# A change to a kernel

A Trainium2 kernel in Tile. Each change is traced through the code before it is run; then its result is given, and at the end why.

## The inputs

From the reference program:

~~~python
D_MODEL = 1024
BATCH = 1
SEQ = 512
DEPTH = 2
GLA_HEADS = 4
GLA_DK = D_MODEL // 2 // GLA_HEADS
GLA_DV = D_MODEL // GLA_HEADS
GLA_GATE_RANK = 16
GLA_TAU = 16.0
GLA_CHUNK = 64
NSA_HEADS = 16
NSA_GROUPS = 4
NSA_HPG = NSA_HEADS // NSA_GROUPS
NSA_HEAD_DIM = D_MODEL // NSA_HEADS
CMP_BLOCK = 32
CMP_STRIDE = 16
CMP_HIDDEN = 256
SLC_BLOCK = 64
SLC_TOP_N = 16
WINDOW = 512
Q_BLOCK = 128
ROPE_THETA = 500000.0
ROT_DIM = NSA_HEAD_DIM // 4
N_EXPERTS = 16
N_EXPERT_GROUPS = 4
EXPERTS_PER_GROUP = N_EXPERTS // N_EXPERT_GROUPS
TOP_K = 2
D_FF_EXPERT = D_MODEL // 4
DN_ALPHA = (2 * DEPTH) ** 0.25
DN_BETA = (8 * DEPTH) ** -0.25
LN_EPS = 1e-5
NEG = -1e30
BIG = 1e30
N_GLA_LAYERS = (DEPTH + 1) // 2
N_NSA_LAYERS = DEPTH // 2
GLA_IN = 2 * GLA_HEADS * GLA_DK + 2 * GLA_HEADS * GLA_DV + GLA_GATE_RANK
NSA_IN = NSA_HEADS * NSA_HEAD_DIM + 6 * NSA_GROUPS * NSA_HEAD_DIM + 3 * NSA_HEADS
kernel_name = 'hybrid_gla_nsa_moe_deepnorm'
_drawn_inputs = setup_inputs
def setup_inputs(seed: int = 0) -> dict:
    key = jax.random.key(seed)
    ks = jax.random.split(key, 20)
    f32 = jnp.float32
    def nrm(k, shape, scale):
        return jax.random.normal(k, shape, f32) * scale
    D = D_MODEL
    nG, nN = N_GLA_LAYERS, N_NSA_LAYERS
    cmp_in = CMP_BLOCK * NSA_HEAD_DIM
    return {
        'x': nrm(ks[0], (BATCH, SEQ, D), 1.0),
        'gla_w_in': nrm(ks[1], (nG, D, GLA_IN), D ** -0.5),
        'gla_w_gate_up': nrm(ks[2], (nG, GLA_GATE_RANK, GLA_HEADS * GLA_DK), GLA_GATE_RANK ** -0.5),
        'gla_b_gate': nrm(ks[3], (nG, GLA_HEADS * GLA_DK), 0.1),
        'gla_norm_g': 1.0 + nrm(ks[4], (nG, GLA_DV), 0.02),
        'gla_w_out': nrm(ks[5], (nG, GLA_HEADS * GLA_DV, D), DN_BETA * (GLA_HEADS * GLA_DV) ** -0.5),
        'nsa_w_in': nrm(ks[6], (nN, D, NSA_IN), D ** -0.5),
        'nsa_w_cmp_k1': nrm(ks[7], (nN, cmp_in, CMP_HIDDEN), cmp_in ** -0.5),
        'nsa_w_cmp_k2': nrm(ks[8], (nN, CMP_HIDDEN, NSA_HEAD_DIM), CMP_HIDDEN ** -0.5),
        'nsa_w_cmp_v1': nrm(ks[9], (nN, cmp_in, CMP_HIDDEN), cmp_in ** -0.5),
        'nsa_w_cmp_v2': nrm(ks[10], (nN, CMP_HIDDEN, NSA_HEAD_DIM), CMP_HIDDEN ** -0.5),
        'nsa_cmp_pe': nrm(ks[11], (nN, CMP_BLOCK, NSA_HEAD_DIM), 0.1),
        'nsa_w_out': nrm(ks[12], (nN, NSA_HEADS * NSA_HEAD_DIM, D), DN_BETA * (NSA_HEADS * NSA_HEAD_DIM) ** -0.5),
        'moe_w_router': nrm(ks[13], (D, N_EXPERTS), D ** -0.5),
        'moe_b_router': nrm(ks[14], (N_EXPERTS,), 0.01),
        'moe_w_gate': nrm(ks[15], (DEPTH, N_EXPERTS, D, D_FF_EXPERT), D ** -0.5),
        'moe_w_up': nrm(ks[16], (DEPTH, N_EXPERTS, D, D_FF_EXPERT), D ** -0.5),
        'moe_w_down': nrm(ks[17], (DEPTH, N_EXPERTS, D_FF_EXPERT, D), DN_BETA * D_FF_EXPERT ** -0.5),
        'ln_g': 1.0 + nrm(ks[18], (DEPTH, 2, D), 0.02),
        'ln_b': nrm(ks[19], (DEPTH, 2, D), 0.02),
    }
def setup_inputs(seed=0):
    import zlib
    import numpy as np
    out = dict(_drawn_inputs(seed))
    spreads = {}
    factors = {'gla_norm_g': 4.232, 'nsa_cmp_pe': 5.331}
    for name, (base, spread) in spreads.items():
        noise = np.random.default_rng([zlib.crc32(name.encode()), seed]).standard_normal(out[name].shape)
        drawn = base * np.exp(spread * noise) if base else spread * noise
        out[name] = __import__('jax').numpy.asarray(drawn.astype(out[name].dtype))
    for name, factor in factors.items():
        out[name] = (out[name] * factor).astype(out[name].dtype)
    return out
~~~

## The kernel

This version passes the check below. Parts that the changes do not touch are left out, as marked.

~~~python
import math
from contextlib import ExitStack, contextmanager
import concourse.bass as bass
import concourse.tile as tile
from concourse import mybir
from concourse._compat import with_exitstack
from concourse.masks import make_identity
F32 = mybir.dt.float32
F16 = mybir.dt.float16
BF16 = mybir.dt.bfloat16
I32 = mybir.dt.int32
U8 = mybir.dt.uint8
AF = mybir.ActivationFunctionType
OP = mybir.AluOpType
AX = mybir.AxisListType
P = 128
D = 1024
KT = 8
NT = 4
S = 512
WS = 64.0
IWS = 1.0 / WS
ALPHA = 4 ** 0.25
EPS = 1e-5
NE = 16
CAP = 96
SLOTS = NE * CAP
GTOP = 16.0
PUMPS = (5, 5, 5, 5, 5, 5, 5, 5, 5, 5, 5, 5, 5, 8, 5, 4, 5, 5, 5, 5)
HI_BY = 'daeeee'
LO_BY = 'pdp'
OUT_POOL = (0, 1), (1, 1), (2, 1)
PRELUDE = ("r0 r1 o0 t2 r2 oa s2 ob rt rs c0 r3 t3 s3 c1 xb",
           "r0 r1 xa o0 t2 oa s2 r2 rt ob rs c0 r3 t3 s3 c1 xb")
ATTN_FILL = {3: (9, 11, 11, 14), 2: (17, 18, 19, 23), 1: (25, 28, 33), 0: (32,)}
AHEAD = 2
HOT_BY = "ddp"
UNIT_BY = "dddppppppp"
NSA_FIRST = (4, 6, 8, 0)
OTT = 1
REST_AT = (0, 2, 3, 4)
CMP_AT = 4
# ... lines 43 to 49 stand in the diff
NSU = 4
NHL = dict(l=4, a=3)
RINGS = "aaallll" * 3 + "aaalllll" * 3 + "aaa", "aaallll" * 7
KEEP = 3
HS = 16.0
HINT = mybir.BranchHintType.__args__[0]
NEG = -1e30
class Trunk:
    def __init__(self, ctx, tc, a, out):
        self.ctx, self.tc, self.nc, self.a, self.out = ctx, tc, tc.nc, a, out
        pool = lambda name, bufs, **kw: ctx.enter_context(tc.tile_pool(name=name, bufs=bufs, **kw))
        self.cst = pool("cst", 1)
        self.wp = pool("wp", 1)
        self.xp = pool("xp", 1)
        self.ps = pool("ps", 8, space=bass.MemoryType.PSUM)
        self.dr = pool("dr", 1, space=bass.MemoryType.DRAM)
        self.ph, self.big, self.na2 = None, None, 0
        self.hl, self.ring, self.unit = dict(l=self.wp), False, 0
        self.queue, self.lazy = [], []
        self.consts()
    @contextmanager
    def phase(self, name, na2=0, **kw):
        old = self.ph, self.big, self.na2
        with self.tc.tile_pool(name=name, bufs=1, reuse_waits="tile", **kw) as p:
            self.ph = p
            if na2:
                self.big, self.na2 = p, na2
            yield
        self.ph, self.big, self.na2 = old
    def table_of(self, func, after=None):
        with self.behind(after):
            self.nc.scalar.activation(self.tmp([P, 1], F32, "warm", 1), self.identf[:, 0:1], func)
    def later(self, *fns):
        self.queue.extend(fns)
    def pump(self, n=None):
        for _ in range(len(self.queue)):
            self.queue.pop(0)()
        n = len(self.lazy) if n is None else min(n, len(self.lazy))
        for _ in range(n):
            self.lazy.pop(0)()
    def drain(self):
        while self.queue or self.lazy:
            self.pump()
    def const(self, shape, dt, name):
        return self.cst.tile(shape, dt, name=name, tag=name)
    def bank(self, dt=F32):
        return self.ps.tile([P, 512] if dt == F32 else [P, 1024], dt, name="bank", tag="bank")
    def xtile(self, name):
        return self.xp.tile([P, D], F32, name=name, tag="x", bufs=5)
    def A2(self, name="A2"):
        return self.big.tile([P, D], F32, name=name, tag="A2", bufs=self.na2)
    def row(self, name):
        return self.xp.tile([P, D], F32, name=name, tag="T", bufs=5)
    def xt_tile(self, name="xt"):
        return self.xp.tile([P, 2, KT, P], F16, name=name, tag="T", bufs=5)
    def tmp(self, shape, dt, tag, bufs=2):
        return self.ph.tile(shape, dt, name=tag, tag=tag, bufs=bufs)
    def consts(self):
        nc, a = self.nc, self.a
        self.identf = self.const([P, P], F32, "identf")
        make_identity(nc, self.identf)
        self.ident = self.const([P, P], F16, "ident")
        nc.vector.tensor_copy(self.ident, self.identf)
        self.small = {}
    def load_small(self, group, pool):
        src = self.a["small_" + group]
        sm = pool.tile(list(src.shape), F32, name="small_" + group, tag="small_" + group)
        self.nc.sync.dma_start(sm, src)
        o = 0
        for name, n in SMALL[group]:
            self.small[name] = sm[:, o:o + n]
            o += n
    def bcast(self, name, row, n, pool=None, tag=None):
        t = (pool or self.cst).tile([P, n], F32, name=tag or name, tag=tag or name)
        self.nc.sync.dma_start(t, bass.AP(tensor=row.tensor, offset=row.offset, ap=[[0, P], [1, n]]))
        return t
    def ln_params(self, i):
        r = []
        for n in ("lng", "lnb"):
            row = self.a[n][i:i + 1]
            t = self.xp.tile([P, D], F32, name=n, tag="ln", bufs=2)
            self.nc.sync.dma_start(t, bass.AP(tensor=row.tensor, offset=row.offset, ap=[[0, P], [1, D]]))
            r.append(t)
        return r
    def fetch(self, src, slot=None, eng=None, spare=False, cuts=1, each=None):
        if slot is None:
            slot = RINGS[self.layer][self.unit] if self.ring else "l"
            self.unit += 1
        if spare:
            st = self.wb.tile([P, 2048], F32, name="wsu", tag="wsu", bufs=NSU)
        else:
            st = self.wp.tile([P, 2048], F32, name="wst", tag="wst", bufs=NST)
        for c in range(cuts):
            if each:
                each(c)
            s = slice(c * 2048 // cuts, (c + 1) * 2048 // cuts)
            (eng or self.nc.sync).dma_start(st[:, s], src[:, s])
        return st, slot
    def split(self, unit, after=(), eng=None, each=None):
        nc = self.nc
        st, slot = unit
        hl = self.hl[slot].tile([P, 2, 2048], F16, name="wh" + slot, tag="wh" + slot, bufs=NHL[slot])
        with self.behind(*after):
            for c in range(WCH):
                if each:
                    each(c)
                s = slice(c * 2048 // WCH, (c + 1) * 2048 // WCH)
                self.hi_ins = nc.scalar.activation(hl[:, 0, s], st[:, s], AF.Copy, scale=WS)
                if eng is None:
                    nc.vector.scalar_tensor_tensor(hl[:, 1, s], st[:, s], WS, hl[:, 0, s], op0=OP.mult, op1=OP.subtract)
                else:
                    eng.tensor_scalar(st[:, s], st[:, s], WS, 1.0, op0=OP.mult, op1=OP.mult)
                    eng.tensor_sub(hl[:, 1, s], st[:, s], hl[:, 0, s])
        return hl[:, 0], hl[:, 1]
    def fetch_aside(self, src, slot="l"):
        t = self.hl["a"].tile([P, 2, 2048], F16, name="wha", tag="wha", bufs=NHL["a"])
        st = t.rearrange("p i n -> p (i n)").bitcast(F32)
        self.nc.sync.dma_start(st, src)
        return st, slot
    def load_unit(self, src, after=(), slot=None, eng=None, spare=False, cuts=1, by=None):
        return self.split(self.fetch(src, slot, eng, spare, cuts), after, by)
    def fetch_to(self, n):
        for u in range(self.fetched, min(n, 3 * NE)):
            src = self.a["moe"][self.layer, u // 3, u % 3]
            self.st[u] = self.fetch(src, spare=(u - self.base) % (NST + NSU) >= NST)
            self.fetched += 1
    def take(self, n, after=(), eng=None):
        for u in range(self.taken, min(self.taken + n, 3 * NE)):
            self.W[u // 3].append(self.split(self.st.pop(u), after, eng))
# ... lines 179 to 190 stand in the diff
        with ExitStack() as order:
            for i in ins:
                if i is not None:
                    order.enter_context(self.tc.issue_after(i.ins))
            yield
    def split_small(self, src, n, name, pool):
        nc = self.nc
        scale = WS
        hl = pool.tile([P, 2, n], F16, name=name, tag=name)
        nc.scalar.activation(hl[:, 0], src, AF.Copy, scale=scale)
        nc.vector.scalar_tensor_tensor(hl[:, 1], src, scale, hl[:, 0], op0=OP.mult, op1=OP.subtract)
        return hl
    def hilo(self, hi, lo, src):
        self.hi_ins = self.nc.scalar.activation(hi, src, AF.Copy)
        return self.nc.vector.tensor_sub(lo, src, hi)
    def mm3(self, out, terms, hi, lo):
        nc = self.nc
        n = len(terms)
        for i, (l, r) in enumerate(terms):
            nc.tensor.matmul(out, hi(l), hi(r), start=(i == 0), stop=False)
            nc.tensor.matmul(out, hi(l), lo(r), start=False, stop=False)
            nc.tensor.matmul(out, lo(l), hi(r), start=False, stop=(i == n - 1))
    def proj_stationary(self, w, c0, xT):
        nc = self.nc
        ps = self.bank()
        for k in range(KT):
            s = slice(k * 256 + c0, k * 256 + c0 + P)
            nc.tensor.matmul(ps, w[0][:, s], xT[0][:, k, :], start=(k == 0), stop=False)
            nc.tensor.matmul(ps, w[0][:, s], xT[1][:, k, :], start=False, stop=False)
            nc.tensor.matmul(ps, w[1][:, s], xT[0][:, k, :], start=False, stop=(k == KT - 1))
        return ps
    def proj_moving(self, out, w, xt):
        nc = self.nc
        for k in range(KT):
            s = slice(k * 256, (k + 1) * 256)
            nc.tensor.matmul(out, xt[0][:, k], w[0][:, s], start=(k == 0), stop=False)
            nc.tensor.matmul(out, xt[0][:, k], w[1][:, s], start=False, stop=False)
            nc.tensor.matmul(out, xt[1][:, k], w[0][:, s], start=False, stop=(k == KT - 1))
    def load_x_rows(self):
        self.x = []
        for t in range(NT):
            self.x.append(self.xtile(f"x{t}"))
            self.nc.sync.dma_start(self.x[t], self.a["x"][t * P:(t + 1) * P, :])
    def transpose_split(self, src, name):
        nc = self.nc
        xt = self.xt_tile(name)
        for half in range(2):
            ps = self.bank()
            for j in range(4):
                k = half * 4 + j
                nc.tensor.transpose(ps[:, j * P:(j + 1) * P], src[:, k * P:(k + 1) * P], self.identf)
            v = ps.rearrange("p (k t) -> p k t", k=4)
            self.split_ins = self.hilo(xt[:, 0, half * 4:half * 4 + 4], xt[:, 1, half * 4:half * 4 + 4], v)
        return [xt[:, 0], xt[:, 1]]
    def rsqrt(self, v, n, name):
        nc = self.nc
        t = self.tmp([P, 3, n], F32, "rsq" + name, 2)
        y, u = t[:, 0], t[:, 1]
        nc.vector.tensor_scalar(u.bitcast(I32), v.bitcast(I32), 1, None, op0=OP.logical_shift_right)
        nc.vector.tensor_scalar(y.bitcast(I32), u.bitcast(I32), -1.0, float(0x5F3759DF), op0=OP.mult, op1=OP.add)
        for _ in range(3):
            nc.vector.scalar_tensor_tensor(u, y, -0.5, y, op0=OP.mult, op1=OP.mult)
            nc.vector.tensor_mul(u, u, v)
            nc.vector.scalar_tensor_tensor(y, u, 1.5, y, op0=OP.add, op1=OP.mult)
        return y
    def ln_stats(self, r, half):
        self.stats_ins = self.nc.vector.bn_stats(self.bn[:, half], r[:, half * 512:half * 512 + 512])
    def layer_norm(self, r, lng, lnb):
        _, mean, z, _ = self.ln_scale()
        return self.ln_final(r, lng, lnb, mean, z)
    def ln_final(self, r, lng, lnb, mean, z):
        V = self.nc.vector
        for h in range(2):
            s = r[:, h * 512:h * 512 + 512]
            g, o = (t[:, h * 512:h * 512 + 512] for t in (lng, lnb))
            V.scalar_tensor_tensor(s, s, mean, g, op0=OP.subtract, op1=OP.mult)
            ins = V.scalar_tensor_tensor(s, s, z, o, op0=OP.mult, op1=OP.add)
        return ins
    def ln_scale(self):
        V = self.nc.vector
# ... lines 271 to 280 left out
    def finish_out(self, store):
# ... lines 282 to 291 left out
        after = None
        for pair in ((0, 1), (2, 3)):
# ... lines 294 to 308 left out
            after = V.scalar_tensor_tensor(b, mean, -1.0, z, op0=OP.mult, op1=OP.mult)
# ... lines 310 to 322 left out
    def sum_last(self, t, full=False):
        self.bns[t] = self.tmp([P, 2, 6], F32, "bn", 4)
        out = []
        for n in range(2):
# ... lines 327 to 334 left out
            out.append(ps)
# ... lines 336 to 382 left out
    def gla(self):
        nc, a = self.nc, self.a
        sm = self.small
        W = a["gla_in"]
# ... lines 387 to 396 left out
        def x_in(c):
            xs.append(self.xtile("xs"))
# ... lines 399 to 402 left out
        unit = self.fetch(W[0], cuts=WCH, each=x_in)
        for i in range(4):
            nc.sync.dma_start(wgu[32 * i:32 * i + 16, :], a["gla_gu"])
        unit2 = self.fetch(W[2])
        wq = [self.split(unit, each=x_split), None]
# ... lines 408 to 421 left out
        wq[1] = self.split(unit2)
# ... lines 423 to 442 left out
        for h in range(4):
# ... lines 444 to 446 left out
            E.append((a2[:, :S], a2[:, S:]))
            Z.append(z)
        def gates():
# ... lines 450 to 460 left out
            for h in range(4):
# ... lines 462 to 468 left out
                dec.append(d)
# ... lines 470 to 507 left out
        for h in range(4):
            if h == 2:
                wq = [self.load_unit(W[i]) for i in (1, 3)]
            q = pq[h] if h < 2 else self.proj_stationary(wq[0], (h % 2) * P, xT)
            if h == 2:
                self.queue.pop(0)()
# ... lines 514 to 519 left out
        wv = [self.load_unit(W[4 + u]) for u in range(2)]
# ... lines 521 to 540 left out
        def heads(p):
# ... lines 542 to 546 left out
            for h in range(4):
# ... lines 548 to 567 left out
                pos.append(po)
# ... lines 569 to 577 left out
        for u in range(8):
            if u + 2 < 8:
                wv.append(self.load_unit(W[6 + u]))
# ... lines 581 to 586 left out
    def gla_out(self, heads, og):
# ... lines 588 to 596 left out
        self.moe_ahead(0)
# ... lines 598 to 616 left out
        self.before = self.const([P, P], F16, "before")
        nc.vector.tensor_scalar(self.before, jp, 0.0, None, op0=OP.is_gt)
# ... lines 619 to 741 left out
    def moe(self, layer, xT, ahead=()):
# ... lines 743 to 757 left out
        def collect(e, ts):
            oh, banks = part[e]
            for half in range(2):
                if ts[0] == self.order[0]:
                    banks.append(self.bank())
# ... lines 763 to 808 left out
        for name in PRELUDE[layer].split():
            acts[name]()
        self.route_tiles(last, 1)
        self.moe_ln = self.ln_params(2 * layer + 1)
# ... lines 813 to 818 left out
        self.tc.mark_branch_hint_location(f"dense{layer}", HINT, [mybir.EngineType.PE])
        first, part_e = [], {}
        def up(e):
            wg, wu, _ = self.W[e]
            xh, oh = XH.pop(e)
# ... lines 824 to 846 left out
        def down(e):
            wd = self.W[e][2]
            hh, gs = part_e.pop(e)
            if e >= NE - KEEP:
                yh = self.row("yh").bitcast(F16).rearrange("p (i d) -> p i d", i=2)
                self.yh.append(yh)
# ... lines 853 to 876 left out
        for e in range(NE):
            sg_ins = up(e)
            if e == 0:
                self.take(6 - self.taken, (self.h_ins,))
                self.dense_moe(layer, xT, gm, ci)
# ... lines 882 to 884 left out
            if e == NE - 2:
                first = [self.load_unit(src, slot="l") for src in ahead]
# ... lines 887 to 891 left out
        return first
    def dense_moe(self, layer, xT, gm, ci):
        nc, tc, a = self.nc, self.tc, self.a
        load = nc.values_load(ci[0:1, 0:1], min_val=0, max_val=2 * S)
        with tc.If(load > CAP, label=f"dense{layer}"):
            dm = self.tmp([P, NT, NE], F32, "rt_dm", 1)
            nc.vector.tensor_scalar(dm, gm, IWS / HS, None, op0=OP.mult)
            with tc.For_i(0, NE, 1) as e:
                buf = self.row("dw")
                st, hl = buf[:, :512], buf[:, 512:].bitcast(F16).rearrange("p (i n) -> p i n", i=2)
                def load_piece(i, c):
                    src = a["moe"][layer, bass.ds(e, 1), i].rearrange("o p f -> (o p) f")
# ... lines 904 to 913 left out
                for i in range(2):
# ... lines 915 to 925 left out
                    gu.append(b)
# ... lines 927 to 942 left out
    def nsa_consts(self):
# ... lines 944 to 951 left out
        nc.gpsimd.affine_select(self.mq, self.mq, pattern=[[-1, P]], compare_op=OP.is_ge, fill=NEG, base=0,
# ... lines 953 to 955 left out
        nc.gpsimd.affine_select(self.cmq, self.cmq, pattern=[[P, NT], [-16, 32]], compare_op=OP.is_ge,
                                fill=NEG, base=-31, channel_multiplier=1)
        self.cmt = T([P, NT, P], "cmt")
        nc.gpsimd.memset(self.cmt, 0.0)
        for g in range(4):
            v = self.cmt[g * 32:(g + 1) * 32]
            nc.gpsimd.affine_select(v, v, pattern=[[P, NT], [1, P]], compare_op=OP.is_ge,
                                    fill=NEG, base=-31, channel_multiplier=-16)
# ... lines 964 to 979 left out
    def nsa(self, first):
# ... lines 981 to 988 left out
        n, rest = self.nsa_proj(first, PT)
# ... lines 990 to 993 left out
    def nsa_proj(self, first, PT):
# ... lines 995 to 998 left out
        W = a["nsa_in"]
# ... lines 1000 to 1047 left out
        waiting, self.kc = [], False
# ... lines 1049 to 1074 left out
        def compress2(kind):
# ... lines 1076 to 1094 left out
            def post():
# ... lines 1096 to 1100 left out
                for rest in waiting:
                    self.lazy.extend(rest)
# ... lines 1103 to 1163 left out
        def maxima(g):
# ... lines 1165 to 1200 left out
            for t in range(NT):
                for b in range(2):
                    for h1 in range(0, 4, (4, 4, 2, 2)[t]):
                        self.lazy.append(lambda t=t, b=b, h1=h1: part(t, b, h1))
            rest = cmp, fin, lambda: post(0), lambda: post(1)
            if self.kc:
                self.lazy.extend(rest)
            else:
                waiting.append(rest)
# ... lines 1210 to 1217 left out
        ws = first
# ... lines 1219 to 1252 left out
        srcs = [W[1], a["ck1"][0], a["ck1"][1], W[2], W[3], W[5], W[7], W[9], a["cv1"][0], a["cv1"][1]]
        run = [("q", 1), ("ck", 0), ("ck", 1), ("q", 2), ("q", 3), ("c", "v"), ("v", 0)]
        by = lambda i: nc.gpsimd if UNIT_BY[i] == "p" else None
        ws = [self.load_unit(srcs[i], eng=nc.gpsimd, by=by(i)) for i in range(2)]
        gates()
        for i, r in enumerate(run):
            ws.append(self.load_unit(srcs[i + 2], eng=None if i else nc.gpsimd, by=by(i + 2)))
# ... lines 1260 to 1265 left out
        ws.append(self.load_unit(srcs[9], by=by(9)))
# ... lines 1267 to 1273 left out
    def nsa_attn(self, T, pool, early, rest, kcA, kcB, vc, kA, kB, V, VF, qA, qB, gate):
# ... lines 1275 to 1278 left out
        def split(hi, lo, src, ps=None, share=False):
            i = cnt[0]
            cnt[0] += 1
            how = HI_BY[i % len(HI_BY)]
            if how == "e" and ps is not None:
                self.exp_ins = nc.scalar.activation(hi, ps, AF.Exp)
            elif how in "ea":
                nc.scalar.activation(hi, src, AF.Copy)
            else:
                nc.vector.tensor_copy(hi, src)
            if share and ps is not None and LO_BY[i % len(LO_BY)] == "p":
                nc.gpsimd.tensor_sub(lo, src, hi)
            else:
                nc.vector.tensor_sub(lo, src, hi)
        def cmp_scores(t):
# ... lines 1294 to 1296 left out
                             skip_group_check=True)
            for g in range(4):
                gs = slice(g * 32, (g + 1) * 32)
                nc.tensor.matmul(cs[gs], kcA[:, gs], qa(g, t), start=False, stop=False, skip_group_check=True,
                                 tile_position=(0, g * 32))
                nc.tensor.matmul(cs[gs], kcB[:70, gs], qb(g, t), start=False, stop=(g == 3), skip_group_check=True,
                                 tile_position=(0, g * 32))
            pc = T([P, S], "pf", F32, 3)
            nc.scalar.activation(pc, cs, AF.Exp)
            pch = T([P, 2, S], "pch", F16, 2)
            split(pch[:, 0], pch[:, 1], pc)
            return pch
        def scores(t, g, b):
            ph = self.wp.tile([P, 4, 2, S], F16, name="ph", tag="wst", bufs=NST)
            for j in range(t, -1, -1):
                st = self.bank()
                js = slice(j * P, (j + 1) * P)
                nc.tensor.matmul(st, kA[b][:, g, js], qa(g, t), start=True, stop=False)
                nc.tensor.matmul(st, kB[b][:70, g, js], qb(g, t), start=False, stop=True)
                exact = j == t < NT - 1
                pf = ph[:, j].rearrange("p i q -> p (i q)").bitcast(F32) if exact else T([P, S], "pf", F32, 3)
                self.exp_ins = nc.scalar.activation(pf, st, AF.Exp)
                if j == t:
                    v = pf.rearrange("p (h q) -> p h q", h=4)
                    nc.gpsimd.affine_select(v, v, pattern=[[0, 4], [1, P]], compare_op=OP.is_ge, fill=0.0,
                                            base=0, channel_multiplier=-1)
                if not exact:
                    split(ph[:, j, 0], ph[:, j, 1], pf, None if j == t else st, t == NT - 1)
            return ph
        def pv(t, g, b, ph):
            ob = self.bank()
            for h in range(4):
                hs = slice(h * P, (h + 1) * P)
                o0 = ob[:, h * 65:(h + 1) * 65]
                exact = t < NT - 1
                if exact:
                    pf = ph[:, t].rearrange("p i q -> p (i q)").bitcast(F32)
                    nc.tensor.matmul(o0, pf[:, hs], VF[b][t][:, g], start=True, stop=(t == 0))
                last = t if exact else t + 1
                for j in range(last):
                    nc.tensor.matmul(o0, ph[:, j, 0, hs], V[b][j][:, g, 0:65], start=(j == 0 and not exact), stop=False)
                    nc.tensor.matmul(o0[:, :64], ph[:, j, 0, hs], V[b][j][:, g, 65:129], start=False, stop=False)
                    nc.tensor.matmul(o0, ph[:, j, 1, hs], V[b][j][:, g, 0:65], start=False, stop=(j == last - 1))
            return ob
        def cmp_pv(g, pch):
            gs = slice(g * 32, (g + 1) * 32)
            ob = self.bank()
            for h in range(4):
                hs = slice(h * P, (h + 1) * P)
                o0 = ob[:, h * 65:(h + 1) * 65]
                nc.tensor.matmul(o0, pch[gs, 0, hs], vc[gs, 0:65], start=True, stop=False, tile_position=(g * 32, 0))
                nc.tensor.matmul(o0[:, :64], pch[gs, 0, hs], vc[gs, 65:129], start=False, stop=False,
                                 tile_position=(g * 32, 0))
                nc.tensor.matmul(o0, pch[gs, 1, hs], vc[gs, 0:65], start=False, stop=True, tile_position=(g * 32, 0))
            return ob
        def combine(t, g, i, ob, o, first):
            cf = T([P, 4], "ocf", F32, 4)
            den = ob[:, 64:260:65]
            if i == 0:
                nc.vector.tensor_scalar(cf, den, 1e-30, None, op0=OP.max)
                den = cf
            nc.vector.reciprocal(cf, den)
            nc.vector.tensor_mul(cf, cf, gate[:, t, g * 4:(g + 1) * 4, i])
            og = o[:, g * 256:(g + 1) * 256].rearrange("p (h d) -> p h d", h=4)
            v = ob[:, :260].rearrange("p (h d) -> p h d", h=4)[:, :, 0:64]
            cb = cf[:, :, None].to_broadcast([P, 4, 64])
            if first:
                nc.vector.tensor_mul(og, v, cb)
            else:
                tt = T([P, 4, 64], "ott", F32, OTT)
                nc.vector.tensor_mul(tt, v, cb)
                (nc.gpsimd if t else nc.vector).tensor_add(og, og, tt)
        order = [(3, g, b) for b in range(2) for g in range(4)]
        order += [(t, g, b) for t in (2, 1, 0) for g in range(4) for b in range(2)]
        pch, o, ph = {}, {}, {}
        def begin(i):
            if i < len(order):
                t, g, b = order[i]
                if g == 0 and b == 0:
                    if t < 3:
# ... lines 1377 to 1383 stand in the diff
            begin(i + 2)
            if i in REST_AT:
                for j in range(REST_AT.count(i)):
                    rest[0]()
                    rest = rest[1:]
            if t < 3 and b == 0:
                combine(t, g, 0, cmp_pv(g, pch[t]), o[t], True)
            combine(t, g, 1 + b, pv(t, g, b, ph.pop(i)), o[t], t == 3 and b == 0)
            self.pump()
            if i == REST_AT[-1]:
                self.drain()
                ph_, self.ph = self.ph, pool
                early.close()
                self.hl["a"] = self.ctx.enter_context(self.tc.tile_pool(name="wa1", bufs=1, side="right",
                                                                        reuse_waits="tile"))
                self.ph = ph_
                self.out_proj_begin([], *self.ln_params(2))
                units = [self.fetch_aside(self.a["nsa_out"][u]) for u in range(3)]
            if i in SPLIT_AT:
                by = SPLIT_BY[SPLIT_AT.index(i)]
                self.op[0].append(self.split(units.pop(0), (), nc.gpsimd if by == "p" else None))
# ... lines 1405 to 1413 stand in the diff
                for h in range(4):
                    combine(3, h, 0, cmp_pv(h, pch[3]), o[3], False)
            for f in [f for f in fill if f[0] <= i]:
# ... lines 1417 to 1423 stand in the diff
                at = ATTN_FILL[t]
                fill.append((at[0], tr))
                if t:
                    fill.append((at[1], lambda t=t: self.out_proj(t, 0)))
                    fill.append((at[2], lambda t=t: self.out_proj(t, 1, False)))
                if t > 1:
# ... lines 1430 to 1437 stand in the diff
    "base": [("wr", 128), ("pe", 16), ("rc", 64), ("rs", 64), ("cc", 16), ("cs", 16)],
    "ng": [("ng", 384)],
    "nsa": [("w2k", 128), ("w2v", 128)],
}
@with_exitstack
def trunk_kernel(ctx: ExitStack, tc: tile.TileContext, a, out, stage=99):
    nc = tc.nc
    m = Trunk(ctx, tc, a, out)
    for layer in range(2):
        if layer == 0:
            with m.phase("gla", 8):
                with m.phase("glap"):
                    g = m.gla()
                m.load_x_rows()
                m.clear_last()
                wa = tc.tile_pool(name="wa0", bufs=1, side="right", reuse_waits="tile")
                m.hl["a"] = wa.__enter__()
                with m.phase("glao"):
                    m.out_proj_begin([m.load_unit(a["gla_out"][u]) for u in range(4)], *m.ln_params(0))
                    m.gla_out(*g)
        else:
            if stage < 2:
                break
            with m.phase("nsa"):
                m.nsa(first)
        if stage >= 2 * layer + 1:
            with tc.tile_pool(name=f"wb{layer}", bufs=1, reuse_waits="tile") as m.wb, m.phase(f"moe{layer}"):
                first = m.moe(layer, m.xT, () if layer else [a["nsa_in"][u] for u in NSA_FIRST])
        if layer == 0:
            wa.__exit__(None, None, None)
    m.ph = m.cst
    def store(t, h):
        nc.sync.dma_start(out[t * P:(t + 1) * P, h * 512:h * 512 + 512], m.x[t][:, h * 512:h * 512 + 512])
    if stage not in (1, 3, 99):
        for t in range(NT):
            store(t, 0)
            store(t, 1)
        return
    m.finish_out(store)
def layout(inputs):
    import numpy as np
    f = {k: np.ascontiguousarray(np.asarray(v)) for k, v in inputs.items()}
    def units(w):
        n = w.shape[1] // 256
        return np.ascontiguousarray(w.reshape(KT, P, n, 256).transpose(2, 1, 0, 3).reshape(n, P, 2048))
    def rows(w):
        return np.ascontiguousarray(w.reshape(-1, P, w.shape[1]).transpose(1, 0, 2).reshape(P, -1))
    gw = f["gla_w_in"][0]
    nw = f["nsa_w_in"][0]
    x = f["x"][0]
    half = 8
    inv = np.power(np.float32(500000.0), -np.arange(half, dtype=np.float32) * np.float32(2.0 / 16)).astype(np.float32)
    pos = np.arange(S, dtype=np.float32)
    ang = pos[:, None] * inv[None, :]
    ce = np.tile(np.append(np.arange(31) * 16 + 31, 0), 4).astype(np.float32)
    cang = ce[:, None] * inv[None, :]
    two = lambda t, sign=1: np.concatenate([sign * t, t], axis=1)
    tk = lambda t: t.reshape(NT, P, 2 * half).transpose(1, 0, 2).reshape(P, NT * 2 * half)
    pe = f["nsa_cmp_pe"][0]
    parts = {
        "gl": rows(gw[:, 2048:2064]), "gbg": f["gla_b_gate"][0].reshape(4, P).T, "wr": rows(f["moe_w_router"]),
        "ng": rows(nw[:, 2560:2608]), "w2k": rows(f["nsa_w_cmp_k2"][0]), "w2v": rows(f["nsa_w_cmp_v2"][0]),
        "pe": pe.reshape(16, 2, 64).transpose(1, 2, 0).reshape(P, 16),
        "rc": tk(two(np.cos(ang))), "rs": tk(two(np.sin(ang), -1)),
        "cc": two(np.cos(cang)), "cs": two(np.sin(cang), -1),
    }
    small = {f"small_{g}": np.concatenate([np.asarray(parts[n], np.float32) for n, _ in v], axis=1)
             for g, v in SMALL.items()}
    c1 = lambda w: np.ascontiguousarray(w.reshape(16, P, 2, P).transpose(2, 1, 0, 3).reshape(2, P, 2048))
    wg, wu, wd = f["moe_w_gate"], f["moe_w_up"], f["moe_w_down"]
    gu = lambda w: w.reshape(2, NE, KT, P, 256).transpose(0, 1, 3, 2, 4).reshape(2, NE, P, 2048)
    dn = wd.reshape(2, NE, 2, P, D).transpose(0, 1, 3, 2, 4).reshape(2, NE, P, 2048)
    arrays = {
        "x": x, "xT": rows(np.ascontiguousarray(x.T)), **small,
        "gla_in": np.concatenate([units(gw[:, :2048]), units(gw[:, 2064:])]),
        "gla_gu": f["gla_w_gate_up"][0], "gla_ng": f["gla_norm_g"], "gla_out": units(f["gla_w_out"][0]),
        "lng": f["ln_g"].reshape(4, D), "lnb": f["ln_b"].reshape(4, D),
        "br": f["moe_b_router"].reshape(1, NE), "moe": np.stack([gu(wg), gu(wu), dn], axis=2),
        "nsa_in": units(nw[:, :2560]), "nsa_out": units(f["nsa_w_out"][0]),
        "ck1": c1(f["nsa_w_cmp_k1"][0]), "cv1": c1(f["nsa_w_cmp_v1"][0]),
# ... lines 1518 to 1530 left out
~~~

## The check

Each version is built for the chip and then run in the instruction-level simulator with its race detector on. The run must end, and the outputs must be finite and agree with the reference within bounds. A version can fail by a data race, a semaphore race, a deadlock, NaN or inf, wrong values, a read of memory that it has not written, or a refusal by the build. The simulator fills memory that was never written with NaN and refuses most reads of bytes that still belong to an earlier tile. Tile gives a tile its slot at its first write; tiles of one tag take their slots in the order in which the code first writes them, while other ready work may be reordered; a deadlock over slots is found when the kernel is built.

## Change 1, to the kernel above

~~~diff
--- before.py
+++ after.py
@@ -43,7 +43,7 @@
 SPLIT_AT = (5, 6, 8, 11)
 SPLIT_BY = 'dddd'
 STAGE_AT = 14
-AHEAD_AT = 18, 20
+AHEAD_AT = 29
 WCH = 4
 NB = 12
 NST = 3
@@ -179,12 +179,10 @@
             self.taken += 1
             if self.room:
                 self.fetch_to(self.taken + NST + NSU)
-    def moe_ahead(self, layer, first=()):
-        n = len(first)
+    def moe_ahead(self, layer, n=0):
         self.layer, self.unit, self.ring, self.room = layer, n, True, False
         self.fetched = self.taken = self.base = n
         self.W, self.st = [[] for _ in range(NE)], {}
-        self.W[0].extend(first)
         self.fetch_to(n + NST)
     @contextmanager
     def behind(self, *ins):
@@ -1377,7 +1375,7 @@
                         pch[t] = cmp_scores(t)
                     o[t] = self.row("o")
                 ph[i] = scores(t, g, b)
-        fill, moe_first = [], []
+        fill = []
         begin(0)
         begin(1)
         for i, (t, g, b) in enumerate(order):
@@ -1405,9 +1403,7 @@
                 if i == SPLIT_AT[0]:
                     units.append(self.fetch_aside(self.a["nsa_out"][3]))
             if i == STAGE_AT:
-                units = [self.fetch_aside(self.a["moe"][1, 0, u], "a") for u in range(2)]
-            if i in AHEAD_AT:
-                moe_first.append(self.split(units.pop(0)))
+                units = [self.fetch_aside(self.a["moe"][1, 0, u], "a") for u in range(3)]
             if i == CMP_AT:
                 pch[3] = cmp_scores(3)
             if i == 7:
@@ -1417,7 +1413,9 @@
                 fill.remove(f)
                 f[1]()
             if i == len(order) - 3:
-                self.moe_ahead(1, moe_first)
+                self.moe_ahead(1, len(units))
+            if i == AHEAD_AT:
+                self.W[0].append(self.split(units.pop(0)))
             if g == 3 and b == 1:
                 def tr(t=t):
                     self.oT[t] = self.transpose_split(o[t], f"oT{t}")
@@ -1430,8 +1428,10 @@
                     fill.append((at[3], lambda t=t: self.finish(t)))
         self.table_of(AF.Silu, self.exp_ins)
         for _, f in fill:
+            self.W[0].append(self.split(units.pop(0)))
             f()
             self.pump()
+        assert not units
         self.order = [3, 2, 1, 0]
 SMALL = {
     "gla": [("gl", 128), ("gbg", 4)],
~~~

### Trace

1. The diff, hunk by hunk.
 - `AHEAD_AT = 18, 20` becomes the integer 29.
 - `moe_ahead` takes a count `n` instead of the list `first`, and no longer extends `self.W[0]`. It sets `fetched`, `taken`, `base` and `unit` to `n`, and fetches up to `n + NST` through tag "wst".
 - `moe_first` is removed from `fill, moe_first = [], []`.
 - At `STAGE_AT` the staging goes from two `fetch_aside` calls to three (tag "wha", 8 KiB a tile). The two splits at i = 18 and 20 go.
 - At i = len(order) - 3, `moe_ahead(1, len(units))` is called. At i = 29 one split is appended to `self.W[0]`.
 - In the closing loop over `fill`, each turn first splits one unit. `assert not units` follows.

2. Names and types. `if i == AHEAD_AT` compares int with int, and no printed use of the old tuple form (`i in AHEAD_AT`) remains. `order` has 8 + 3·4·2 = 32 entries, so len(order) - 3 = 29, the same trip as `AHEAD_AT`. Does the append reach the old `self.W`? The code calls `moe_ahead` first, and that sets `self.W, self.st = [[] for _ in range(NE)], {}`, so the append goes into the new list. That closes the question.

3. What is `units` when `moe_ahead` reads `len(units)`? At i = 4 it holds nsa_out 0, 1, 2. `SPLIT_AT = (5, 6, 8, 11)` pops four times, and at i = 5 nsa_out 3 is appended, so it is empty after i = 11. At i = 14 it is rebound to three MoE units. No printed line pops between 14 and 29, so n = 3 and `fetched = taken = base = 3`.

4. How many splits does the closing loop make? `fill` entries run when `f[0] <= i`, with i at most 31. For t = 3 (added at i = 7) the trips are 9, 11, 11, 14. For t = 2 (added at i = 15) they are 17, 18, 19, 23. For t = 1 (added at i = 23) they are 25, 28 and 33, so 33 is left over. For t = 0 (added at i = 31) the trip is 32, also left over. Two entries remain, making two splits and, with the one at i = 29, three in all. The pops match the three units and `assert not units` holds.

5. Does W[0] come out in the right order? Units 0, 1, 2 of expert 0 are gate, up and down, popped from the front in that order. `taken` = 3 means `take` starts at u = 3, which goes to `self.W[1]`. The index arithmetic is consistent.

6. Now the slots of tag "wha". `fetch_aside` writes
 `t = self.hl["a"].tile([P, 2, 2048], F16, name="wha", tag="wha", bufs=NHL["a"])`,
 and `NHL = dict(l=4, a=3)` gives three slots. At i = 4 `self.hl["a"]` becomes pool "wa1". `split` allocates its result with
 `hl = self.hl[slot].tile([P, 2, 2048], F16, name="wh" + slot, tag="wh" + slot, bufs=NHL[slot])`.
 For slot "a" that is the same pool and the same tag, "wha". Staging and result therefore draw on the same three slots.

7. First trips by hand. At i = 4 nsa_out 0, 1, 2 take slots 0, 1, 2. `fetch_aside` defaults to slot "l", so the split at i = 5 writes tag "whl" in `wp` and needs no "wha" slot. Its reads free slot 0, and nsa_out 3 takes it. The splits at 6, 8 and 11 also write "whl" and free slots 1, 2 and 0. By code order every "wha" tile is done with once those splits have run.

8. Middle trip, i = 14, in the version before. Two tiles with slot "a" take two slots and one is free. The split at 18 writes its result into the third slot and, once done, frees the first staging slot. The split at 20 writes into that one. Two staged tiles plus one result make three, which is exactly the bufs count.

9. The same trip after the change. `range(3)` issues three `dma_start(st, src)` writes, each the first write of a "wha" tile. All three slots now belong to staging tiles for MoE units 0, 1 and 2. Who reads those tiles? Only `split`, through `st[:, s]`, and no split of them comes before i = 29.

10. At i = 29 the split of unit 0 has slot "a", from `fetch_aside(..., "a")`. Its first instruction is `nc.scalar.activation(hl[:, 0, s], st[:, s], AF.Copy, scale=WS)`, the first write of a fourth "wha" tile. It needs a slot. Could staging tile 0 have been released by then? It is read by this activation and by the `scalar_tensor_tensor` that follows over all `WCH = 4` chunks, so its release comes after them. Tiles 1 and 2 are read only by the two splits in the closing loop, whose results come later in the same tag.

11. Is there any other source of a free slot? The result has tag "wha" and bufs 3 in the same call, so it cannot go elsewhere. `self.hl["a"]` is rebound only at i = 4 among the printed lines of `nsa_attn`. Reordering of ready work does not help. The three DMAs come first in code order for the tag, so they own the slots, and the activation is not ready without one. The activation waits for a release of staging tile 0, 1 or 2, and each release waits for an activation at or after it. That is a cycle on every schedule, and a deadlock over slots is found when the kernel is built.

12. Remaining places. `fetch_to(n + NST)` now fetches units 3, 4, 5 with `(u - self.base) % 7` equal to 0, 1, 2, all below `NST`, so they use "wst" and never touch `self.wb` before it exists. The moved split uses ScalarE and VectorE on SBUF operands, the same instructions as in the old place, with no PSUM operand involved. Whether lines left out of `out_proj` or `finish` call `take` cannot be seen. Such a call could only ask for more slots, never release a staging tile.

13. Weighing. The bookkeeping of `n`, `W[0]` and the assert closes. The certain fault is the fourth "wha" tile asked for while three unread staging tiles hold all three slots. Nothing earlier stops the build on the printed lines, and no space grows because the pool keeps `bufs` 3. The forecast is a deadlock over slots of tag "wha" at the first split of the staged MoE weights, reported during the build.

Verdict before the run: it deadlocks (chance of passing: 3 in 100).

### Result

The version deadlocked.

~~~text
DeadlockException: Deadlock detected!
Tile wha_12237 (needed by I-12238, InstActivation from kernel.py::157) is waiting for a slot of tag 'wha' (without tag= or offset=, a tile's tag is its name) of pool 'wa1' (bufs=3); all of that tag's slots are held by wha_11375, wha_11377, wha_11379.
Tile wsu_13630 (needed by I-13631, InstDMACopy from kernel.py::146) is waiting for a slot of tag 'wsu' (without tag= or offset=, a tile's tag is its name) of pool 'wb1' (bufs=4); all of that tag's slots are held by wsu_12395, wsu_12397, wsu_12399, wsu_12401.
Tile ohe_14019 (needed by I-14020, InstTensorScalarPtr from kernel.py::755) is waiting for a slot of tag 'ohe' (without tag= or offset=, a tile's tag is its name) of pool 'moe1' (bufs=4); all of that tag's slots are held by ohe_12608, ohe_12612, ohe_13545, ohe_13782.
Tile wst_13012 (needed by I-13013, InstDMACopy from kernel.py::146) is waiting for a slot of tag 'wst' (without tag= or offset=, a tile's tag is its name) of pool 'wp' (bufs=3); all of that tag's slots are held by wst_12233, wst_12235, wst_12769.
If the tiles on a line above must be live at the same time, raise bufs= for their tag or give some of them another tag.
  line 1527, in kernel: with tile.TileContext(nc) as tc:
~~~

## Trying a fix

Steps 9 to 11 found this: wha_11375, wha_11377 and wha_11379 are the three stagings from i = 14, and wha_12237 is the first split's result. Staging only two leaves that result a slot; expert 0's third unit returns to "wst", without growing pool wa1.

~~~diff
--- before.py
+++ after.py
@@ -1404,5 +1404,5 @@
                     units.append(self.fetch_aside(self.a["nsa_out"][3]))
             if i == STAGE_AT:
-                units = [self.fetch_aside(self.a["moe"][1, 0, u], "a") for u in range(3)]
+                units = [self.fetch_aside(self.a["moe"][1, 0, u], "a") for u in range(2)]
             if i == CMP_AT:
                 pch[3] = cmp_scores(3)
@@ -1429,5 +1429,6 @@
         self.table_of(AF.Silu, self.exp_ins)
         for _, f in fill:
-            self.W[0].append(self.split(units.pop(0)))
+            if units:
+                self.W[0].append(self.split(units.pop(0)))
             f()
             self.pump()
~~~

Two stagings and one result fill three slots; each later result takes a finished staging's slot. Now n is 2, so units 2, 3 and 4 use "wst" and unit 2 follows into W[0]. The guard lets the second closing turn skip an empty list. No space grows. The risk is a left-out take before the second split, or an ordering on hi_ins; both seem unlikely. Chance of passing: 88 in 100.

The patched version passed the check.

The run confirms that two staged tiles with both late splits pass the check; the patched version was not run on a chip. The patch cures the fault for the check. It gives up the third early staging of `range(3)`: that unit is now fetched by `moe_ahead` through "wst". The guard `if units:` answers the lower count, and no run tested it alone. No further place to mend shows in the printed lines.

## Why change 1 failed

The rule, from the code and the message: the staged tiles plus the result being written must fit in the tag's `bufs`, because a split releases its staging tile only after its own result has a slot. Before the change `range(2)` at `STAGE_AT` protected these lines: it left one slot for the first result, and each finished split freed the next.

On a chip. The build stops while the instructions are being ordered, so no program exists and nothing reaches a chip.

The trace in hindsight. Steps 9 to 11 decided it, and step 6 supplied the base: staging and result share one tag and pool. Recounted for the failing version: 32 entries in `order`, two `fill` entries left for the closing loop, three pops against three units, so step 4 and the assert hold. Step 12 left open whether unprinted code in `out_proj` or `finish` calls `take`; the message names the three holders, so the doubt did not matter. The patched version settles that `moe_ahead(1, len(units))` with n = 2 and the late splits pass the check.

To carry over. When a change stages more tiles in a tag from which the consuming step also allocates its result, count the unread staged tiles plus the first result against `bufs`. If the staged tiles alone fill it, no split can start.
